# A change to a kernel

A Trainium2 kernel in raw Bass. Each change is traced through the code before it is run; then its result is given, and at the end why.

## The inputs

From the reference program:

~~~python
D_MODEL = 1024
BATCH = 1
SEQ = 1024
DEPTH = 1
DEC_BATCH = 8
DEC_SEQ = 1
PAST_LEN = 8192
PAGE_SIZE = 128
CHUNK = 128
A_HEADS = 8
A_WIDTH = D_MODEL
A_HEAD_DIM = A_WIDTH // A_HEADS
POOL_WINDOWS = (2, 4, 8, 16)
POOL_GROUPS = len(POOL_WINDOWS)
B_WIDTH = D_MODEL // 2
B_GROUP_DIM = B_WIDTH // POOL_GROUPS
B_OUT_GROUP = D_MODEL // POOL_GROUPS
W_MAX = max(POOL_WINDOWS)
POOL_STATE = W_MAX - 1
PROJ_COLS = 2 * A_WIDTH + B_WIDTH + 2 * D_MODEL
N_EXPERT_GROUPS = 4
EXPERTS_PER_GROUP = 8
N_EXPERTS = N_EXPERT_GROUPS * EXPERTS_PER_GROUP
TOP_K_IN_GROUP = 2
D_EXPERT = 128
N_MOD = 6
EPS = 1e-6
kernel_name = "hybrid_chunkgmlp_pool_hmoe_step"
_drawn_inputs = setup_inputs
def setup_inputs(seed: int = 0) -> dict:
    key = jax.random.key(seed)
    ks = jax.random.split(key, 32)
    f32 = jnp.float32
    nrm = lambda k, shape, s: jax.random.normal(k, shape, f32) * s
    gain = lambda k, shape: 1.0 + 0.1 * jax.random.normal(k, shape, f32)
    L = DEPTH
    return {
        "x_prompt": nrm(ks[0], (BATCH, SEQ, D_MODEL), 1.0),
        "x_sample": nrm(ks[1], (DEC_BATCH, DEC_SEQ, D_MODEL), 1.0),
        "c_prompt": nrm(ks[2], (BATCH, D_MODEL), 1.0),
        "c_sample": nrm(ks[3], (DEC_BATCH, D_MODEL), 1.0),
        "state_pool": nrm(ks[4], (L, DEC_BATCH, POOL_STATE, B_WIDTH), 1.0),
        "w_ada": nrm(ks[5], (L, D_MODEL, N_MOD * D_MODEL), 0.3 * D_MODEL ** -0.5),
        "b_ada": nrm(ks[6], (L, N_MOD * D_MODEL), 0.02),
        "g_pre_mix": gain(ks[7], (L, D_MODEL)),
        "g_post_mix": gain(ks[8], (L, D_MODEL)),
        "g_pre_ffn": gain(ks[9], (L, D_MODEL)),
        "g_post_ffn": gain(ks[10], (L, D_MODEL)),
        "w_in": nrm(ks[11], (L, D_MODEL, PROJ_COLS), D_MODEL ** -0.5),
        "ln_v_g": gain(ks[12], (L, A_WIDTH)),
        "ln_v_b": nrm(ks[13], (L, A_WIDTH), 0.02),
        "w_spatial": nrm(ks[14], (L, A_HEADS, CHUNK, CHUNK), CHUNK ** -0.5),
        "b_spatial": gain(ks[15], (L, A_HEADS, CHUNK)),
        "w_pool": nrm(ks[16], (L, POOL_GROUPS, B_GROUP_DIM, B_OUT_GROUP), B_GROUP_DIM ** -0.5),
        "pool_scale": gain(ks[17], (L, D_MODEL)),
        "w_out": nrm(ks[18], (L, D_MODEL, D_MODEL), D_MODEL ** -0.5),
        "w_router_grp": nrm(ks[19], (L, D_MODEL, N_EXPERT_GROUPS), D_MODEL ** -0.5),
        "b_router_grp": nrm(ks[20], (L, N_EXPERT_GROUPS), 0.01),
        "w_router_exp": nrm(ks[21], (L, D_MODEL, N_EXPERTS), D_MODEL ** -0.5),
        "b_router_exp": nrm(ks[22], (L, N_EXPERTS), 0.01),
        "w_exp_gate": nrm(ks[23], (L, N_EXPERTS, D_MODEL, D_EXPERT), D_MODEL ** -0.5),
        "w_exp_up": nrm(ks[24], (L, N_EXPERTS, D_MODEL, D_EXPERT), D_MODEL ** -0.5),
        "w_exp_down": nrm(ks[25], (L, N_EXPERTS, D_EXPERT, D_MODEL), D_EXPERT ** -0.5),
    }
def setup_inputs(seed=0):
    import zlib
    import numpy as np
    out = dict(_drawn_inputs(seed))
    spreads = {}
    factors = {'g_post_ffn': 3.259,
     'ln_v_b': 2.774,
     'b_spatial': 2.685,
     'b_router_grp': 5.039,
     'b_router_exp': 4.071}
    for name, (base, spread) in spreads.items():
        noise = np.random.default_rng([zlib.crc32(name.encode()), seed]).standard_normal(out[name].shape)
        drawn = base * np.exp(spread * noise) if base else spread * noise
        out[name] = __import__('jax').numpy.asarray(drawn.astype(out[name].dtype))
    for name, factor in factors.items():
        out[name] = (out[name] * factor).astype(out[name].dtype)
    return out
~~~

## The kernel

This version passes the check below. Parts that the changes do not touch are left out, as marked.

~~~python
from contextlib import ExitStack
import concourse.bass as bass
from concourse import mybir
F32 = mybir.dt.float32
F32R = mybir.dt.float32r
BF16 = mybir.dt.bfloat16
U32 = mybir.dt.uint32
ALU = mybir.AluOpType
ACT = mybir.ActivationFunctionType
AX_X = mybir.AxisListType.X
P = 128
EPS = 1e-6
PAST_ALL = 1 << 20
def wait(eng, sem, value):
    if isinstance(value, int) and value <= 0:
        return
    eng.wait_ge(sem, value)
def wait_apart(eng, sem, value, passed):
    eng.wait_ge(sem, value)
    eng.sem_inc(passed, 1)
def wait_apart_if(eng, sem, value, passed):
    if isinstance(value, int) and value <= 0:
        return
    wait_apart(eng, sem, value, passed)
def run_steps(eng, step, first, last, loop_from, loop_to, many=2):
    assert (loop_to - loop_from) % many == 0
    for q in range(first, loop_from):
        step(q, q % many, q // many, False)
    with eng.Fori(0, (loop_to - loop_from) // many) as i:
        for s in range(many):
            q0 = loop_from + s
            step(i * many + q0, q0 % many, i + q0 // many, True)
    for q in range(loop_to, last):
        step(q, q % many, q // many, False)
# ... lines 35 to 45 left out
def trunk_step(nc, x_prompt, x_sample, c_prompt, c_sample, state_pool, w_ada, b_ada, g_pre_mix,
# ... lines 47 to 50 left out
    _, SEQ, D = x_prompt.shape
    NS = x_sample.shape[0]
    KD = D // P
    NT = SEQ // P
    TOK = SEQ + NS
    NC = NS + 1
    PRM = NS
    AW = D
# ... lines 59 to 70 left out
    NE = w_exp_gate.shape[1]
    FE = w_exp_gate.shape[3]
# ... lines 73 to 76 left out
    h2_dram = nc.dram_tensor("h2", [TOK, D], F32).ap()
    list_dram = nc.dram_tensor("token_lists", [SLOTS * NE, 2], U32).ap()
    out_dram = nc.dram_tensor("expert_outs", [2 * TOK, D], F32).ap()
    merged_dram = nc.dram_tensor("merged", [KD, P, SEQ], F32).ap()
    with ExitStack() as ctx:
        def sem(name):
# ... lines 83 to 89 stand in the diff
        ident = keep("ident", [P, P], F32)
        vecT = keep("vecT", [P, NMOD + 5 * KD], F32)
        cT = keep("cT", [P, KD, NC], F32)
        modT = keep("modT", [P, NMOD, NC], F32)
        A1T = keep("A1T", [P, KD, NC], F32)
# ... lines 95 to 108 left out
        rowsT = keep("rowsT", [P, 4, KD, NC], F32)
        sel = keep("sel", [NC, P], F32)
# ... lines 111 to 117 left out
        gix = keep("gix", [P, 8], U32)
# ... lines 119 to 123 left out
        eix = keep("eix", [P, 8], U32)
# ... lines 125 to 140 left out
        pos = keep("pos", [P, 2], F32)
        lrow = [keep(f"lrow{i}", [P, 1], U32) for i in range(2)]
        tid = keep("tid", [P, 1], F32)
# ... lines 144 to 150 stand in the diff
        ms2 = keep("ms2", [P, 4], F32)
        rs2 = keep("rs2", [P, 4], F32)
        big = Place(nc, keep.end, END)
        hT_hi = big("hT_hi", [P, KD, TOK], F32R)
        lo_at = big.at
        hT_lo = big("hT_lo", [P, KD, TOK], F32R)
        early = Place(nc, lo_at, big.at)
        adaV = early("adaV", [P, 4, KD, 256], F32)
        v = Place(nc, big.at, END)
        wv_hi = v("wv_hi", [P, KD, AW], F32R)
        wv_lo = v("wv_lo", [P, KD, AW], F32R)
        wv_raw = v("wv_raw", [P, 2, AW], F32)
# ... lines 163 to 171 left out
        c9 = early("c9", [NC, D], F32)
        sc9 = early("sc9", [NC, D], F32)
# ... lines 174 to 179 left out
        dT = f("dT", [P, NG, TOK], F32)
# ... lines 181 to 208 left out
        rws = w("rws", [NC, 4, D], F32)
# ... lines 210 to 225 left out
        RING = 8
        e = Place(nc, ring_at, moe_at)
        wgu = [e(f"wgu{i}", [P, 2, KD, FE], F32) for i in range(RING)]
        wd = [e(f"wd{i}", [P, D], F32) for i in range(RING)]
        e = Place(nc, moe_at, END)
# ... lines 231 to 238 stand in the diff
        f1 = e("f1", [P, 2, D], F32)
        ff = e("ff", [P, 2, D], F32)
        fj = e("fj", [P, D], F32)
        fo = e("fo", [P, 2, D], F32)
        PS = ctx.enter_context(nc.psum_tensor("PS", [P, 8, 512], F32))
# ... lines 244 to 280 left out
        hg_in = sems("hg_in", HG)
        we_in = sems("we_in", RING)
        hg_tr = sem("hg_tr")
        hgT_a = sem("hgT_a")
        hgT_b = sem("hgT_b")
# ... lines 286 to 293 stand in the diff
        o_in = sem("o_in")
        o_gather = sem("o_gather")
        o_pe = sem("o_pe")
        o_act = sem("o_act")
        o_dve = sem("o_dve")
# ... lines 299 to 307 left out
        pool_passed = sem("pool_passed")
        sp_tr = sem("sp_tr")
        vfs_in = sems("vfs_in", 2)
        small_in = sem("small_in")
# ... lines 312 to 330 left out
        w_hi_k = sem("w_hi_k")
        w_lo_k = sem("w_lo_k")
# ... lines 333 to 372 left out
        CH = 256
        CPM = CH // P
        NADA_V = 2 * D // CH
        NADA_F = NMOD // CPM - NADA_V
# ... lines 377 to 390 left out
        def f_over(eng):
            eng.wait_ge(blk_mm, NG + 3 * HD)
            eng.wait_ge(yb_mm, HD + TWO)
            eng.wait_ge(mod_made, NADA_V + HD)
# ... lines 395 to 400 left out
        def _(sp):
            def ada_chunk(n, slot, ring):
                wait(sp, ada_mm, n - 3)
                sp.dma_start(ring[:, slot], w_ada_k[:, :, bass.ds(n * CH, CH)]).then_inc(ada_in[slot], 16)
            def x_tile(q, par, half, looped):
# ... lines 406 to 408 left out
                else:
                    sp.dma_start(xbuf[:, par, :], xp[bass.ds(q - 1, 1)].rearrange("a p d -> p (a d)")
                                 ).then_inc(x_in[par], 16)
            def v_store(q, par, looped):
                wait(sp, v_made, q + 1)
                if not looped and q == 0:
                    sp.dma_start(chunk_v[0, :, 0, :], vg[0:NS, par, :]).then_inc(v_out[par], 16)
# ... lines 416 to 430 stand in the diff
                if looped or q >= 3:
                    v_store(q - 3, 1 - par, looped)
            run_steps(sp, step, 2, NQ + 3, 4, 8)
# ... lines 434 to 443 left out
            for g in range(NG):
                load_block(g, g % 3, bass.ds(WCOL["p"] + g * P, P))
            def f_step(q, par, half, looped):
                for j, part in enumerate(("u", "ga", "gb")):
                    load_block(q * 3 + (NG + j), (NG + j) % 3, bass.ds(q * P + WCOL[part], P))
                sp.wait_ge(mix_mm, q + 1)
                sp.dma_start(vf[:, par], v_dram[:, :, bass.ds(q * P, P)].rearrange("t p c -> p t c")
                             ).then_inc(vf_in[par], 16)
                sp.dma_start(vfs[:, par], chunk_v[0, :, 0, bass.ds(q * P, P)]).then_inc(vfs_in[par], 16)
                sp.wait_ge(yb_mm, q + 1)
                sp.dma_start(wpl[:, par], w_pool[0, bass.ds(half, 1), :, par * P:(par + 1) * P]
                             .rearrange("g c o -> c (g o)")).then_inc(wpl_in[par], 16)
                for a in range(2):
                    ada_chunk(q * 2 + (NADA_V + a), 2 * par + a, adaF)
            run_steps(sp, f_step, 0, HD, 0, HD - 2)
# ... lines 459 to 462 left out
            for k in range(KD):
                wait(sp, w_lo_k, KD + k - 1 if k >= 2 else 0)
                sp.dma_start(wo_raw[:, k % 2, :], w_out[0, k * P:(k + 1) * P, :]).then_inc(w_in_rows[k % 2], 16)
            def load_x(q, par, looped):
# ... lines 467 to 469 left out
                else:
                    sp.dma_start(xw[:, par, :], xp[bass.ds(q - 1, 1)].rearrange("a p d -> p (a d)")
                                 ).then_inc(x_in[par], 16)
            def load_m(q, par, looped):
                wait(sp, ht_lo_made, q + (NQ - 1) if looped or q >= 2 else 0)
                sp.dma_start(mt[:, par], merged_dram[:, :, bass.ds((q - 1) * P, P)]
                             .rearrange("k p t -> p k t")).then_inc(mt_in[par], 16)
            def store_h2(q, par, looped):
                r = rows_of(q, looped)
                sp.wait_ge(h2_made, q + 1)
                dst = h2_dram[SEQ:TOK, :] if r == NS else (
                    h2_dram[0:SEQ, :].rearrange("(t p) d -> t p d", p=P)[bass.ds(q - 1, 1)]
# ... lines 482 to 491 left out
            run_steps(sp, w_step, 0, NQ + 1, 2, 8)
            sp.wait_ge(y_mm, NQ)
            sp.wait_ge(ht_lo_made, 2 * NQ)
            def load_expert(n, s, uses, looped):
                wait(sp, down_mm, n - (RING - 1))
                one = bass.ds(n, 1)
                sp.dma_start(wgu[s][:, 0], w_exp_gate[0, one].rearrange("a (p k) f -> p (a k) f", k=KD)
                             ).then_inc(we_in[s], 16)
                sp.dma_start(wgu[s][:, 1], w_exp_up[0, one].rearrange("a (p k) f -> p (a k) f", k=KD)
# ... lines 501 to 505 left out
            sp.dma_start(lst[:, :], LISTS[0:P, :]).then_inc(lst_in, 16)
            for n in range(1, RING):
                load_expert(n, n, 0, False)
            run_steps(sp, load_expert, RING, NE, RING, NE, RING)
            sp.wait_ge(down_mm, NE)
            sp.wait_ge(cnt_made, 2)
            for par in range(2):
                sp.wait_ge(eo_out[par], ROWS_OUT)
            fullest = sp.value_load(most_u[0:1, 0:1], min_val=0, max_val=TOK)
            with sp.If(fullest > P):
                with sp.Fori(1, NQ) as c:
                    with sp.Fori(0, NE) as x:
                        one = bass.ds(x, 1)
                        sp.dma_start(idx[0][:, :], LISTS[bass.ds(c * P, P), bass.ds(x * 2, 2)]).then_inc(o_in, 16)
                        sp.dma_start(wgu[0][:, 0], w_exp_gate[0, one].rearrange("a (p k) f -> p (a k) f", k=KD)
                                     ).then_inc(o_in, 16)
                        sp.dma_start(wgu[0][:, 1], w_exp_up[0, one].rearrange("a (p k) f -> p (a k) f", k=KD)
# ... lines 523 to 537 left out
            def store_y(q, par, half, looped):
# ... lines 539 to 543 left out
                else:
                    sp.dma_start(y_prompt[0, bass.ds((q - 1) * P, P), :], fo[:, par, :]).then_inc(y_out[par], 16)
            run_steps(sp, store_y, 0, NQ, 1, NQ - 2)
# ... lines 547 to 552 left out
        def _(pool):
            pool.memset(ident[:, :], 0.0).then_inc(consts, 1)
            pool.wait_ge(consts, 1)
            pool.affine_select(out=ident[:, :], in_=ident[:, :], compare_op=ALU.not_equal, fill=1.0,
# ... lines 557 to 576 left out
            def root(n, src, tmp, scale, made, tmp_made, out, out_made):
                wait_apart(pool, made, n + 1, pool_passed)
                pool.tensor_scalar(tmp, src, scale, EPS, ALU.mult, ALU.add).then_inc(tmp_made, 1)
# ... lines 580 to 588 left out
            def keep_h(q, par, looped):
                wait(pool, ht_lo_made, q + 1)
                if not looped and q == 0:
                    for src, dst in ((ht_hi, hT_hi), (ht_lo, hT_lo)):
                        pool.tensor_copy(dst[:, :, SEQ:TOK], src[par][:, :, 0:NS].bitcast(F32)).then_inc(hT_kept, 1)
                else:
                    at = bass.ds((q - 1) * P, P)
# ... lines 596 to 606 left out
            run_steps(pool, step, 0, NQ + 2, 4, 8)
# ... lines 608 to 611 left out
            def f_step(q, par, half, looped):
                pool.wait_ge(mg_made, q + 1)
                pool.dma_start(merged_dram[bass.ds(q, 1)].rearrange("a p t -> p (a t)"),
                               mg[:, par, :]).then_inc(mg_out[par], 16)
            run_steps(pool, f_step, 0, HD, 0, HD - 2)
# ... lines 617 to 624 left out
            def scatter(q, looped):
                r = rows_of(q, looped)
                wait_apart(pool, slot_made, q + 1, pool_passed)
                for k in range(2):
                    pool.indirect_dma_start(list_dram, bass.IndirectOffsetOnAxis(lrow[k][0:r, :], 0),
# ... lines 630 to 637 left out
            run_steps(pool, w_step, 0, NQ + 3, 4, 8)
# ... lines 639 to 641 left out
            for t in hg:
                z = pool.memset(t[:, :], 0.0)
            z.then_inc(hg_zero, 1)
# ... lines 645 to 672 stand in the diff
            for par in range(2):
                pool.wait_ge(eo_out[par], ROWS_OUT)
            fullest = pool.value_load(most_u[0:1, 0:1], min_val=0, max_val=TOK)
            with pool.If(fullest > P):
                with pool.Fori(1, NQ) as c:
                    with pool.Fori(0, NE) as x:
                        m = (c - 1) * NE + x
                        wait_apart(pool, o_in, m * 64 + 64, pool_passed)
# ... lines 681 to 687 stand in the diff
                        wait_apart(pool, o_out, m * 16 + 16, pool_passed)
            def f_root(q, par, looped):
                r = rows_of(q, looped)
                root(q + 2 * NQ, ss[0:r, par:par + 1], ms[0:r, par:par + 1], 1.0 / D, sum_made, sum_mean,
                     rstd[0:r, par:par + 1], sum_root)
# ... lines 693 to 700 stand in the diff
                act.dma_start(vecs[VEC[n]:VEC[n] + KD, :], g.rearrange("o (k p) -> (o k) p", p=P)
                              ).then_inc(vec_in, 16)
            act.wait_ge(consts, 3)
# ... lines 704 to 712 left out
            act.wait_ge(small_in, 32)
            act.activation(sc9[:, :], c9[:, :], ACT.Silu).then_inc(c_silu, 1)
            def x_norm(q, par, half, looped):
                rows = NS if not looped and q == 0 else P
                wait(act, x_in[par], half * 16 + 16)
                wait(act, xT_made, q)
                act.activation(xn[0:rows, :], xbuf[0:rows, par, :], ACT.Square,
                               accum_out=ss[0:rows, par:par + 1]).then_inc(sum_made, 1)
                wait(act, sum_root, q + 1)
                act.activation(xn[0:rows, :], xbuf[0:rows, par, :], ACT.Copy,
                               scale=rstd[0:rows, par:par + 1]).then_inc(x_normed, 1)
# ... lines 724 to 729 left out
            def v_gelu_of(q, par, half, looped):
                rows = NS if not looped and q == 0 else P
                wait(act, v_mm, q + 1)
                wait(act, v_out[par], half * 16)
                act.activation(vg[0:rows, par, :], banks(2 + 2 * par, 2)[0:rows, :], ACT.Gelu_apprx_tanh
                               ).then_inc(v_gelu, 1)
            x_norm(0, 0, 0, False)
            x_norm(1, 1, 0, False)
            for k in range(KD):
                act.wait_ge(w_in_rows[k % 2], 16 * (k // 2 + 1))
                act.activation(wv_hi[:, k, :], wv_raw[:, k % 2, :], ACT.Copy).then_inc(w_hi_k, 1)
            def step(q, par, half, looped):
                if looped or q >= 2:
                    v_gelu_of(q - 2, par, half - 1, looped)
                if looped or q < NQ:
                    h_high(q, par, looped)
                if looped or 1 <= q < NQ - 1:
                    x_norm(q + 1, 1 - par, half + par, looped)
            run_steps(act, step, 0, NQ + 2, 4, 8)
# ... lines 749 to 777 left out
            run_steps(act, f_step, 0, HD, 0, HD - 2)
# ... lines 779 to 786 left out
            for k in range(KD):
                act.wait_ge(w_in_rows[k % 2], 16 * (KD // 2 + k // 2 + 1))
                act.activation(wo_hi[:, k, :], wo_raw[:, k % 2, :], ACT.Copy).then_inc(w_hi_k, 1)
# ... lines 790 to 797 left out
            def y_square(q, par, looped):
                r = rows_of(q, looped)
                wait_apart(act, y_mm, q + 1, passed)
                act.activation(x2[0:r, bass.ds(q, 1), :].rearrange("p a d -> p (a d)"), banks(2 * par, 2)[0:r, :],
                               ACT.Square, accum_out=ss2[0:r, par:par + 1]).then_inc(sum_made, 1)
            def x2_square(q, par, half, looped):
# ... lines 804 to 807 left out
                act.activation(h2[0:r, par, :], x2[0:r, bass.ds(q, 1), :].rearrange("p a d -> p (a d)"),
# ... lines 809 to 834 left out
            run_steps(act, w_step, 0, NQ + 3, 4, 8)
            act.wait_ge(lg_mm, NQ)
            def turned_b(n, s):
                par = s % 2
                act.wait_ge(hg_tr, n + 1)
                wait(act, gu_mm, n - 1)
                act.activation(hgT[par][:, 4:8, :].rearrange("p k n -> p (k n)"), PS[:, 1, :], ACT.Copy
                               ).then_inc(hgT_b, 1)
            def store_e(n, s, uses):
                par = s % 2
                act.wait_ge(down_mm, n + 1)
                wait(act, eo_out[par], uses * 16)
# ... lines 847 to 858 stand in the diff
            run_steps(act, e_step, 0, NE + 1, RING, NE - RING, RING)
            act.wait_ge(cnt_made, 2)
            fullest = act.value_load(most_u[0:1, 0:1], min_val=0, max_val=TOK)
# ... lines 862 to 869 stand in the diff
                wait_apart_if(act, f_made, q - 1, passed)
                act.activation(f1[0:r, par, :], yg[0:r, par, 0, :], ACT.Copy, scale=wts[0:r, bass.ds(q, 1), 0]
                               ).then_inc(f1_made, 1)
# ... lines 873 to 880 left out
            run_steps(act, end_step, 0, NQ, 2, 8)
        @block.vector
        def _(dve):
            dve.wait_ge(pre_tr, KD)
            dve.tensor_copy(cT[:, :, :].rearrange("p k n -> p (k n)"), PS[:, 6, 0:KD * NC]).then_inc(pre_cp, 1)
            dve.wait_ge(pre_tr, KD + 1)
            dve.tensor_copy(vecT[:, :], PS[:, 7, 0:NV]).then_inc(pre_cp, 1)
            def mod_chunks(n, many, bank):
                dve.wait_ge(ada_mm, n + many)
                rows = many * CPM
                at = bass.ds(n * CPM, rows)
                dve.tensor_tensor(modT[:, at, :],
                                  PS[:, bank, 0:rows * NC].rearrange("p (m n) -> p m n", n=NC),
                                  vecT[:, at].unsqueeze(2).to_broadcast([P, rows, NC]), ALU.add
                                  ).then_inc(mod_made, 1)
            dve.wait_ge(pre_cp, 2)
            for n in range(NADA_V):
                mod_chunks(n, 1, 2 + n % 4)
            dve.wait_ge(mod_made, NADA_V)
            dve.scalar_tensor_tensor(A1T[:, :, :], modT[:, KD:2 * KD, :], 1.0,
                                     vecT[:, VEC["pre_mix"]:VEC["pre_mix"] + KD].unsqueeze(2)
                                     .to_broadcast([P, KD, NC]), ALU.add, ALU.mult).then_inc(prep_made, 1)
            dve.tensor_scalar(psh[:, :], vecT[:, VEC["pool_scale"]:VEC["pool_scale"] + KD], 0.5, None,
                              ALU.mult).then_inc(prep_made, 1)
            dve.wait_ge(later_in, LATER)
            dve.wait_ge(consts, 2)
            dve.tensor_tensor(w00d[:, :, :], w00[:, :].unsqueeze(2).to_broadcast([NS, HD, NS]),
                              ident[0:NS, 0:NS].unsqueeze(1).to_broadcast([NS, HD, NS]), ALU.mult
                              ).then_inc(prep_made, 1)
            dve.reciprocal(invc[:, :], inv_n[:, :]).then_inc(prep_made, 1)
            for k in range(KD):
                dve.wait_ge(w_hi_k, k + 1)
                dve.tensor_tensor(wv_lo[:, k, :], wv_raw[:, k % 2, :], wv_hi[:, k, :].bitcast(F32),
                                  ALU.subtract).then_inc(w_lo_k, 1)
            dve.wait_ge(prep_made, 1)
            def h_of(q, par, looped):
                sample = not looped and q == 0
                cols = NS if sample else P
                sl = slice(0, NS) if sample else slice(PRM, PRM + 1)
# ... lines 920 to 922 left out
                dve.tensor_tensor(h[:, :, 0:cols], ps, A1T[:, :, sl].to_broadcast([P, KD, cols]), ALU.mult
# ... lines 924 to 928 left out
            def h_low(q, par, looped):
                cols = NS if not looped and q == 0 else P
                wait(dve, ht_hi_made, q + 1)
                dve.tensor_tensor(ht_lo[par][:, :, 0:cols], h[:, :, 0:cols],
                                  ht_hi[par][:, :, 0:cols].bitcast(F32), ALU.subtract).then_inc(ht_lo_made, 1)
# ... lines 934 to 941 left out
            def v_norm(q, par, looped):
# ... lines 943 to 945 left out
                dve.tensor_scalar(t, t, mv[0:rows, 0:1], vr[0:rows, :], ALU.subtract, ALU.mult
                                  ).then_inc(v_step, 1)
                dve.wait_ge(v_step, q * 2 + 1)
                dve.tensor_tensor(t, t, lng[0:rows, :], ALU.mult).then_inc(v_step, 1)
# ... lines 950 to 961 left out
            run_steps(dve, step, 0, NQ + 2, 4, 8)
# ... lines 963 to 970 left out
            def low(n, slot, hslot):
                dve.wait_ge(w_hi_made, n + 1)
                dve.tensor_tensor(w_lo[hslot][:, :, :], wraw[:, slot], w_hi[hslot][:, :, :].bitcast(F32),
                                  ALU.subtract).then_inc(w_lo_made, 1)
# ... lines 975 to 980 left out
            def pool_group(g):
# ... lines 982 to 993 left out
                link(dve.scalar_tensor_tensor(dst, at[:, 16:], 1.0 / w, src[:, 16:], ALU.mult, ALU.subtract))
                link(dve.tensor_tensor(fix[:, 0:w], at[:, 16:16 + w], invc[:, 0:w], ALU.mult))
                dve.tensor_tensor(dT[:, g, 0:w], fix[:, 0:w], src[:, 16:16 + w], ALU.subtract
# ... lines 997 to 1031 left out
            def f_step(q, par, half, looped):
# ... lines 1033 to 1056 left out
                dve.scalar_tensor_tensor(mg[:, par, :], yb1[:, :], psh[:, bass.ds(q, 1)], m0[:, :],
                                         ALU.mult, ALU.add).then_inc(mg_made, 1)
# ... lines 1059 to 1075 left out
            dve.wait_ge(mod_made, NADA_V + HD)
# ... lines 1077 to 1079 left out
            dve.tensor_tensor(rowsT[:, 3], modT[:, 5 * KD:6 * KD, :], g_["post_ffn"], ALU.mult).then_inc(rowsT_made, 1)
            f_over(dve)
            for a in range(4):
                dve.wait_ge(rows_tr, a + 1)
                dve.tensor_copy(rws[:, a, :], banks(2 * a, 2)[0:NC, :]).then_inc(rows_made, 1)
# ... lines 1085 to 1091 left out
            for k in range(KD):
                dve.wait_ge(w_hi_k, KD + k + 1)
                dve.tensor_tensor(wo_lo[:, k, :], wo_raw[:, k % 2, :], wo_hi[:, k, :].bitcast(F32),
                                  ALU.subtract).then_inc(w_lo_k, 1)
            def m_low(q, par, looped):
# ... lines 1097 to 1101 left out
                dve.tensor_tensor(mt_lo[par][:, :, 0:cols], src, mt_hi[par][:, :, 0:cols].bitcast(F32),
                                  ALU.subtract).then_inc(ht_lo_made, 1)
# ... lines 1104 to 1109 left out
            def residual(q, par, half, looped):
# ... lines 1111 to 1113 left out
                dve.scalar_tensor_tensor(yt[0:r, :], banks(2 * par, 2)[0:r, :], rs2[0:r, par:par + 1], g1,
                                         ALU.mult, ALU.mult).then_inc(y_scaled, 1)
# ... lines 1116 to 1118 left out
            def modulate(q, par, looped):
# ... lines 1120 to 1126 left out
                dve.scalar_tensor_tensor(out, turned(x2_at(q, r)), rs2[0:r, 2 + par:3 + par], a2,
                                         ALU.mult, ALU.mult).then_inc(h2_scaled, 1)
# ... lines 1129 to 1139 left out
            def route_of(q, looped):
# ... lines 1141 to 1149 left out
                link(dve.tensor_tensor(t32[0:r, :].rearrange("p (g e) -> p g e", e=EPG),
                                       lg[0:r, 8:NL].rearrange("p (g e) -> p g e", e=EPG),
                                       ohg[0:r, :].unsqueeze(2).to_broadcast([r, NGR, EPG]), ALU.mult))
# ... lines 1153 to 1156 left out
                link(dve.tensor_scalar(ngm[0:r, :], gtop[0:r, 0:1], -1.0, None, ALU.mult))
                link(dve.tensor_tensor(dm[0:r, :], etop[0:r, 1:2], etop[0:r, 0:1], ALU.subtract))
                link(dve.tensor_tensor(oh12[0:r, :, :], iota8[0:r, :].unsqueeze(1).to_broadcast([r, 2, 8]),
                                       ei[0:r, :].unsqueeze(2).to_broadcast([r, 2, 8]), ALU.is_equal))
                for j in range(2):
                    x = dve.tensor_tensor(m12[0:r, j, :].rearrange("p (g e) -> p g e", e=EPG),
                                          ohg[0:r, :].unsqueeze(2).to_broadcast([r, NGR, EPG]),
                                          oh12[0:r, j, :].unsqueeze(1).to_broadcast([r, NGR, EPG]), ALU.mult)
# ... lines 1165 to 1167 left out
                dve.scalar_tensor_tensor(eid[0:r, :], gid[0:r, :].to_broadcast([r, 2]), float(EPG), ei[0:r, :],
                                         ALU.mult, ALU.add).then_inc(eid_made, 1)
            def weights_of(q, looped):
# ... lines 1171 to 1177 left out
                dve.tensor_tensor(wts[0:r, bass.ds(q, 1), 0], rw[0:r, :], pg[0:r, :], ALU.mult).then_inc(route, 1)
                wait_apart(dve, route, q * RC + 16, passed)
                dve.tensor_tensor(wts[0:r, bass.ds(q, 1), 1], wts[0:r, bass.ds(q, 1), 0], e12[0:r, :], ALU.mult
                                  ).then_inc(wts_made, 1)
            def slots_of(q, looped):
                r = rows_of(q, looped)
                wait_apart(dve, pos_mm, q + 1, passed)
                dve.tensor_tensor(mp[0:r, :, :], PS[0:r, 7, 0:NE].unsqueeze(1).to_broadcast([r, 2, NE]),
                                  m12[0:r, :, :], ALU.mult).then_inc(mp_made, 1)
# ... lines 1187 to 1191 left out
                for j in range(2):
                    dve.tensor_scalar(tidu[0:r, j, 1:2], tid[0:r, :], 2.0, float(j), ALU.mult, ALU.add)
                dve.tensor_reduce(pos[0:r, :], mp[0:r, :, :], AX_X, ALU.add).then_inc(slot_step, 1)
                wait_apart(dve, slot_step, q * SC + 1, passed)
                for j in range(2):
                    z = dve.scalar_tensor_tensor(lrow[j][0:r, :], pos[0:r, j:j + 1], float(NE), eid[0:r, j:j + 1],
                                                 ALU.mult, ALU.add)
# ... lines 1199 to 1217 left out
            run_steps(dve, w_step, 0, NQ + 3, 4, 8)
# ... lines 1219 to 1222 left out
            def turned_a(n, s):
                par = s % 2
                dve.wait_ge(hg_tr, n + 1)
                wait(dve, gu_mm, n - 1)
# ... lines 1227 to 1241 stand in the diff
            with dve.If(fullest > P):
# ... lines 1243 to 1257 stand in the diff
                g2 = rws[0:NS, 3, :] if r == NS else G2b[:, :]
                dve.wait_ge(f1_made, q + 1)
                dve.wait_ge(x_in[par], half * 16 + (2 * X_IN[par] + 16))
                wait(dve, f_scaled, q - 1)
                dve.scalar_tensor_tensor(ff[0:r, par, :], yg[0:r, par, 1, :], wts[0:r, bass.ds(q, 1), 1],
                                         f1[0:r, par, :], ALU.mult, ALU.add).then_inc(f_made, 1)
                dve.wait_ge(sum_root, q + (2 * NQ + 1))
                wait(dve, y_out[par], half * 16)
                dve.scalar_tensor_tensor(fo[0:r, par, :], ff[0:r, par, :], rstd[0:r, par:par + 1], g2,
                                         ALU.mult, ALU.mult).then_inc(f_scaled, 1)
                dve.wait_ge(f_scaled, q + 1)
                dve.tensor_tensor(fo[0:r, par, :], fo[0:r, par, :], x2_at(q, r), ALU.add).then_inc(fo_made, 1)
            run_steps(dve, end_step, 0, NQ, 2, 8)
        @block.tensor
        def _(pe):
            pe.wait_ge(consts, 2)
            pe.wait_ge(c_silu, 1)
            for k in range(KD):
                pe.transpose(PS[:, 6, k * NC:(k + 1) * NC], sc9[:, k * P:(k + 1) * P], ident[0:NC, 0:NC]
                             ).then_inc(pre_tr, 1)
            pe.wait_ge(vec_in, 16 * 6)
            pe.transpose(PS[:, 7, 0:NV], vecs[:, :], ident[0:NV, 0:NV]).then_inc(pre_tr, 1)
            def ada_chunk(slot, ring, uses, bank, col):
                pe.wait_ge(ada_in[slot], uses * 16 + 16)
                for m in range(CPM):
                    at = col + m * NC
                    for k in range(KD):
                        mm = pe.matmul(PS[:, bank, at:at + NC], ring[:, slot, k, m * P:(m + 1) * P],
                                       cT[:, k, :], start=(k == 0), stop=(k == KD - 1))
                mm.then_inc(ada_mm, 1)
            def x_turn(q, looped):
# ... lines 1289 to 1291 left out
                for k in range(KD):
                    mm = pe.transpose(banks(0, 2)[:, k * rows:(k + 1) * rows], xn[0:rows, k * P:(k + 1) * P],
                                      ident[0:rows, 0:rows])
                mm.then_inc(xT_made, 1)
            def v_of(q, par, looped):
# ... lines 1297 to 1299 left out
                for half in range(2):
# ... lines 1301 to 1303 left out
                    for k in range(KD):
                        for a, b in ((ht_hi, wv_hi), (ht_hi, wv_lo), (ht_lo, wv_hi)):
# ... lines 1306 to 1310 left out
            for n in range(NADA_V):
                wait(pe, mod_made, n - 3)
                ada_chunk(n % 4, adaV, n // 4, 2 + n % 4, 0)
            x_turn(0, False)
            pe.wait_ge(w_lo_k, KD)
# ... lines 1316 to 1319 left out
            run_steps(pe, step, 1, NQ + 1, 2, 8)
            pe.wait_ge(fc_in, 48)
            pe.wait_ge(v_gelu, NQ)
            for g in range(NG):
                mm = pe.transpose(PS[:, 4, g * NS * PST:(g + 1) * NS * PST], spr[:, g * P:(g + 1) * P],
                                  ident[0:NS * PST, 0:NS * PST])
            mm.then_inc(sp_tr, 1)
            pe.wait_ge(ws_masked, 1)
            for b, bank in ((0, 5), (1, 7)):
                for j in range(4):
                    mm = pe.transpose(PS[:, bank, j * P:(j + 1) * P], ws[:, 4 * b + j, :], ident[:, :])
                mm.then_inc(ws_tr, 1)
            def project(n, hslot, region, smp_at):
                pe.wait_ge(w_lo_made, n + 1)
                for k in range(KD):
                    for j, (a, b) in enumerate(((w_hi, hT_hi), (w_hi, hT_lo), (w_lo, hT_hi))):
# ... lines 1336 to 1339 left out
                        mm = pe.matmul(PS[:, S_BANK, smp_at], a[hslot][:, k, :], b[:, k, SEQ:TOK],
# ... lines 1341 to 1350 left out
            for g in range(NG):
                mm = pe.transpose(PS[0:PST, 4, g * P:(g + 1) * P], ptail[:, g, :], ident[:, :])
            mm.then_inc(tail_tr, 1)
            for g in range(NG):
                mm = pe.transpose(PS[0:NS, 5, g * P:(g + 1) * P], psm[:, g, :], ident[:, :])
# ... lines 1356 to 1363 left out
            def f_step(q, par, half, looped):
# ... lines 1365 to 1371 left out
                for t in range(NT):
                    pe.matmul(banks(REGION["mix"], 2)[:, t * P:(t + 1) * P], vf[:, par, t, :],
                              wsT[:, bass.ds(q, 1), :].rearrange("p a i -> p (a i)"), start=True, stop=True)
                pe.matmul(PS[:, S_BANK, bass.ds(q * NS + SMP["mix"] * KD * NS, NS)], vfs[:, par, :],
                          w00d[:, bass.ds(q, 1), :].rearrange("p a i -> p (a i)"), start=True, stop=True
# ... lines 1377 to 1381 left out
                for j in range(2):
                    pe.matmul(PS[:, REGION["yb"] + j, :], wpl[:, par, :],
                              dT[:, bass.ds(half, 1), j * 512:(j + 1) * 512].rearrange("p a n -> p (a n)"),
                              start=True, stop=True)
                pe.matmul(PS[:, S_BANK, bass.ds(q * NS + SMP["yb"] * KD * NS, NS)], wpl[:, par, :],
                          dT[:, bass.ds(half, 1), SEQ:TOK].rearrange("p a n -> p (a n)"),
                          start=True, stop=True).then_inc(yb_mm, 1)
                pe.wait_ge(mod_made, q + NADA_V)
                for a in range(2):
                    ada_chunk(2 * par + a, adaF, half + NADA_V // 4, MOD_BANK, a * CPM * NC)
            run_steps(pe, f_step, 0, HD, 0, HD - 2)
# ... lines 1393 to 1396 left out
            for a in range(4):
                for k in range(KD):
                    mm = pe.transpose(banks(2 * a, 2)[0:NC, k * P:(k + 1) * P], rowsT[:, a, k, :], ident[:, :])
# ... lines 1400 to 1407 left out
            def y_half(q, par, half, looped):
                r = rows_of(q, looped)
                n = 0
                for k in range(KD):
                    if half == 0 and not looped and q == 0:
                        pe.wait_ge(w_lo_k, KD + k + 1)
# ... lines 1414 to 1418 left out
            def h2_turn(q, par, looped):
# ... lines 1420 to 1422 left out
                for k in range(KD):
                    mm = pe.transpose(banks(4, 2)[:, k * r:(k + 1) * r], h2[0:r, par, k * P:(k + 1) * P],
                                      ident[0:r, 0:r])
# ... lines 1426 to 1458 left out
            run_steps(pe, w_step, 0, NQ + 3, 4, 8)
# ... lines 1460 to 1462 left out
            def turn_in(n, s, uses):
                par = s % HG
                pe.wait_ge(hg_in[par], uses * 16 + 16)
                wait(pe, hgT_a, n)
                wait(pe, hgT_b, n)
# ... lines 1468 to 1476 stand in the diff
                                   start=True, stop=True)
                mm.then_inc(down_mm, 1)
            def e_step(n, s, oct_, looped):
                par = s % 2
                if looped or n < NE:
                    pe.wait_ge(hgT_a, n + 1)
# ... lines 1483 to 1500 stand in the diff
            pe.wait_ge(ysb_made, NE)
            fullest = pe.value_load(most_u[0:1, 0:1], min_val=0, max_val=TOK)
            with pe.If(fullest > P):
                with pe.Fori(1, NQ) as c:
                    with pe.Fori(0, NE) as x:
                        m = (c - 1) * NE + x
                        pe.wait_ge(o_gather, m * 16 + 16)
                        for k in range(KD):
# ... lines 1509 to 1523 stand in the diff
                        mm.then_inc(o_pe, 1)
_INS = ["x_prompt", "x_sample", "c_prompt", "c_sample", "state_pool", "w_ada", "b_ada", "g_pre_mix",
# ... lines 1526 to 1548 left out
~~~

## The check

Each version is built for the chip and then run in the instruction-level simulator with its race detector on. The run must end, and the outputs must be finite and agree with the reference within bounds. A version can fail by a data race, a semaphore race, a deadlock, NaN or inf, wrong values, a read of memory that it has not written, or a refusal by the build. The simulator fills memory that was never written with NaN and refuses most reads of bytes that still belong to an earlier tile.

## Change 1, to the kernel above

~~~diff
--- before.py
+++ after.py
@@ -83,7 +83,7 @@
             return ctx.enter_context(nc.semaphore(name))
         def sems(name, n):
             return [sem(f"{name}{i}") for i in range(n)]
-        HG = 4
+        HG, IX = 4, 8
         BASE = (nc.sbuf_base + 31) // 32 * 32
         END = nc.sbuf_usable_end // 32 * 32
         keep = Place(nc, BASE, BASE + 14336)
@@ -144,7 +144,7 @@
         tidu = keep("tidu", [P, 2, 2], U32)
         none_u = keep("none_u", [P, NQ * NE * 2], U32)
         lst = keep("lst", [P, NE, 2], U32)
-        idx = [keep(f"idx{i}", [P, 2], U32) for i in range(HG)]
+        idx = [keep(f"idx{i}", [P, 2], U32) for i in range(IX)]
         most = keep("most", [P, 1], F32)
         most_u = keep("most_u", [P, 1], U32)
         ss2 = keep("ss2", [P, 4], F32)
@@ -231,8 +231,7 @@
         hg = [e(f"hg{i}", [P, D], F32) for i in range(HG)]
         hgT = [e(f"hgT{i}", [P, KD, P], F32) for i in range(2)]
         ysb = e("ysb", [P, 2, D], F32)
-        sil = e("sil", [P, 2, FE], F32)
-        actv = e("actv", [P, 2, FE], F32)
+        sil = e("sil", [P, 2, P], F32)
         actT = e("actT", [P, 2, P], F32)
         e = Place(nc, ring_at, moe_at)
         yg = e("yg", [P, 2, 2, D], F32)
@@ -286,8 +285,6 @@
         gu_mm = sem("gu_mm")
         silu_made = sem("silu_made")
         act_made = sem("act_made")
-        act_tr = sem("act_tr")
-        actT_made = sem("actT_made")
         down_mm = sem("down_mm")
         ysb_made = sem("ysb_made")
         eo_out = sems("eo_out", 2)
@@ -416,15 +413,17 @@
                 else:
                     sp.dma_start(v_dram[bass.ds(q - 1, 1)].rearrange("a p d -> p (a d)"),
                                  vg[:, par, :]).then_inc(v_out[par], 16)
+            sp.dma_start(c9[0:NS, :], c_sample).then_inc(small_in, 16)
+            sp.dma_start(c9[NS:NC, :], c_prompt).then_inc(small_in, 16)
             for n in range(4):
                 ada_chunk(n, n % 4, adaV)
             x_tile(0, 0, 0, False)
             x_tile(1, 1, 0, False)
-            for n in range(4, NADA_V):
-                ada_chunk(n, n % 4, adaV)
             for k in range(KD):
                 wait(sp, w_lo_k, k - 1)
                 sp.dma_start(wv_raw[:, k % 2, :], w_in_k[:, k, AW:2 * AW]).then_inc(w_in_rows[k % 2], 16)
+                if k % 2:
+                    ada_chunk(4 + k // 2, k // 2, adaV)
             def step(q, par, half, looped):
                 if looped or q < NQ:
                     x_tile(q, par, half, looped)
@@ -645,28 +644,26 @@
             pool.wait_ge(hg_zero, 1)
             pool.wait_ge(lst_in, 16)
             def gather(n, s, oct_):
-                par = s % HG
-                if not isinstance(n, int) or n >= HG:
-                    wait_apart(pool, eo_out[s % 2], (n // 2 - (HG // 2 - 1)) * 16 if isinstance(n, int)
-                               else oct_ * (16 * RING // 2) + 16 * (s // 2 - (HG // 2 - 1)), pool_passed)
-                pool.tensor_copy(idx[par][:, :], lst[:, bass.ds(n, 1), :].rearrange("p a b -> p (a b)")
+                wait_apart_if(pool, eo_out[s % 2], oct_ * (16 * RING // 2) + 16 * (s // 2 - (IX // 2 - 1)), pool_passed)
+                pool.tensor_copy(idx[s % IX][:, :], lst[:, bass.ds(n, 1), :].rearrange("p a b -> p (a b)")
                                  ).then_inc(idx_made, 1)
                 wait_apart_if(pool, hg_tr, n - (HG - 1), pool_passed)
                 wait_apart(pool, idx_made, n + 1, pool_passed)
-                pool.indirect_dma_start(hg[par][:, :], None, h2_dram,
-                                        bass.IndirectOffsetOnAxis(idx[par][:, 0:1], 0),
-                                        bounds_check=TOK - 1, oob_is_err=False).then_inc(hg_in[par], 16)
+                pool.indirect_dma_start(hg[s % HG][:, :], None, h2_dram,
+                                        bass.IndirectOffsetOnAxis(idx[s % IX][:, 0:1], 0),
+                                        bounds_check=TOK - 1, oob_is_err=False).then_inc(hg_in[s % HG], 16)
             def answer(n, s):
                 wait_apart(pool, ysb_made, n + 1, pool_passed)
-                pool.indirect_dma_start(out_dram, bass.IndirectOffsetOnAxis(idx[s % HG][:, 1:2], 0),
+                pool.indirect_dma_start(out_dram, bass.IndirectOffsetOnAxis(idx[s % IX][:, 1:2], 0),
                                         ysb[:, s % 2, :], None,
                                         bounds_check=2 * TOK - 1, oob_is_err=False).then_inc(eo_out[s % 2], 16)
+            LAG = 4
             def e_step(n, s, oct_, looped):
                 if looped or n < NE:
                     gather(n, s, oct_)
-                if looped or n >= 2:
-                    answer(n - 2, s + RING - 2)
-            run_steps(pool, e_step, 0, NE + 2, RING, NE, RING)
+                if looped or n >= LAG:
+                    answer(n - LAG, s + RING - LAG)
+            run_steps(pool, e_step, 0, NE + LAG, RING, NE, RING)
             pool.wait_ge(cnt_made, 2)
             for j in range(HG):
                 pool.wait_ge(hg_in[j], 16 * (NE // HG))
@@ -681,7 +678,7 @@
                         pool.indirect_dma_start(hg[0][:, :], None, h2_dram,
                                                 bass.IndirectOffsetOnAxis(idx[0][:, 0:1], 0),
                                                 bounds_check=TOK - 1, oob_is_err=False).then_inc(o_gather, 16)
-                        wait_apart(pool, o_dve, m * 4 + 4, pool_passed)
+                        wait_apart(pool, o_dve, m * 3 + 3, pool_passed)
                         pool.indirect_dma_start(out_dram, bass.IndirectOffsetOnAxis(idx[0][:, 1:2], 0),
                                                 ysb[:, 0, :], None,
                                                 bounds_check=2 * TOK - 1, oob_is_err=False).then_inc(o_out, 16)
@@ -693,8 +690,6 @@
             run_steps(pool, lambda q, par, half, looped: f_root(q, par, looped), 0, NQ, 1, NQ)
         @block.scalar
         def _(act):
-            act.dma_start(c9[0:NS, :], c_sample).then_inc(small_in, 16)
-            act.dma_start(c9[NS:NC, :], c_prompt).then_inc(small_in, 16)
             act.dma_start(vecs[0:NMOD, :], b_ada.rearrange("o (m p) -> (o m) p", p=P)).then_inc(vec_in, 16)
             for n, g in (("pre_mix", g_pre_mix), ("post_mix", g_post_mix), ("pre_ffn", g_pre_ffn),
                          ("post_ffn", g_post_ffn), ("pool_scale", pool_scale)):
@@ -847,12 +842,12 @@
                 act.activation(ysb[:, par, :], banks(5, 2), ACT.Copy).then_inc(ysb_made, 1)
             def e_step(n, s, oct_, looped):
                 par = s % 2
+                if looped or n + 1 < NE:
+                    turned_b(n + 1, s + 1)
                 if looped or n < NE:
                     act.wait_ge(gu_mm, n + 1)
                     wait(act, act_made, n - 1)
-                    act.activation(sil[:, par, :], PS[:, 2 + par, 0:FE], ACT.Silu).then_inc(silu_made, 1)
-                if looped or n + 1 < NE:
-                    turned_b(n + 1, s + 1)
+                    act.activation(sil[:, par, :], PS[:, 2 + par, 0:P], ACT.Silu).then_inc(silu_made, 1)
                 if looped or n >= 1:
                     store_e(n - 1, s + 1, oct_ * (RING // 2) + (s - 1) // 2)
             turned_b(0, 0)
@@ -862,8 +857,8 @@
             with act.If(fullest > P):
                 with act.Fori(1, NQ) as c:
                     with act.Fori(0, NE) as x:
-                        act.wait_ge(o_pe, ((c - 1) * NE + x) * 4 + 2)
-                        act.activation(sil[:, 0, :], PS[:, 2, 0:FE], ACT.Silu).then_inc(o_act, 1)
+                        act.wait_ge(o_pe, ((c - 1) * NE + x) * 3 + 2)
+                        act.activation(sil[:, 0, :], PS[:, 2, 0:P], ACT.Silu).then_inc(o_act, 1)
             def f1_of(q, par, half, looped):
                 r = rows_of(q, looped)
                 wait_apart(act, x_in[par], half * 16 + (2 * X_IN[par] + 16), passed)
@@ -1227,15 +1222,12 @@
                 dve.tensor_copy(hgT[par][:, 0:4, :].rearrange("p k n -> p (k n)"), PS[:, 0, :]).then_inc(hgT_a, 1)
             def e_step(n, s, oct_, looped):
                 par = s % 2
-                dve.wait_ge(silu_made, n + 1)
-                wait(dve, act_tr, n - 1)
-                dve.tensor_tensor(actv[:, par, :], PS[:, 2 + par, FE:2 * FE], sil[:, par, :], ALU.mult
-                                  ).then_inc(act_made, 1)
                 if looped or n + 1 < NE:
                     turned_a(n + 1, s + 1)
-                dve.wait_ge(act_tr, n + 1)
+                dve.wait_ge(silu_made, n + 1)
                 wait(dve, down_mm, n - 1)
-                dve.tensor_copy(actT[:, par, :], PS[:, 4, 0:P]).then_inc(actT_made, 1)
+                dve.tensor_tensor(actT[:, par, :], PS[:, 2 + par, P:2 * P], sil[:, par, :], ALU.mult
+                                  ).then_inc(act_made, 1)
             turned_a(0, 0)
             run_steps(dve, e_step, 0, NE, RING, NE - RING, RING)
             fullest = dve.value_load(most_u[0:1, 0:1], min_val=0, max_val=TOK)
@@ -1243,15 +1235,13 @@
                 with dve.Fori(1, NQ) as c:
                     with dve.Fori(0, NE) as x:
                         m = (c - 1) * NE + x
-                        dve.wait_ge(o_pe, m * 4 + 1)
+                        dve.wait_ge(o_pe, m * 3 + 1)
                         dve.tensor_copy(hgT[0][:, :, :].rearrange("p k n -> p (k n)"), banks(0, 2)
                                         ).then_inc(o_dve, 1)
                         dve.wait_ge(o_act, m + 1)
-                        dve.tensor_tensor(actv[:, 0, :], PS[:, 2, FE:2 * FE], sil[:, 0, :], ALU.mult
+                        dve.tensor_tensor(actT[:, 0, :], PS[:, 2, P:2 * P], sil[:, 0, :], ALU.mult
                                           ).then_inc(o_dve, 1)
-                        dve.wait_ge(o_pe, m * 4 + 3)
-                        dve.tensor_copy(actT[:, 0, :], PS[:, 4, 0:P]).then_inc(o_dve, 1)
-                        dve.wait_ge(o_pe, m * 4 + 4)
+                        dve.wait_ge(o_pe, m * 3 + 3)
                         dve.tensor_copy(ysb[:, 0, :], banks(5, 2)).then_inc(o_dve, 1)
             def end_step(q, par, half, looped):
                 r = rows_of(q, looped)
@@ -1468,9 +1458,15 @@
                 for k in range(KD):
                     mm = pe.transpose(banks(0, 2)[:, k * P:(k + 1) * P], hg[par][:, k * P:(k + 1) * P], ident[:, :])
                 mm.then_inc(hg_tr, 1)
+            def gate_up(hgt, wgu_, bank):
+                for j in range(2):
+                    for k in range(KD):
+                        mm = pe.matmul(PS[:, bank, j * P:(j + 1) * P], wgu_[:, j, k, :], hgt[:, k, :],
+                                       start=(k == 0), stop=(k == KD - 1))
+                return mm
             def down(n, s):
                 par, slot = s % 2, s % RING
-                pe.wait_ge(actT_made, n + 1)
+                pe.wait_ge(act_made, n + 1)
                 wait(pe, ysb_made, n)
                 for half in range(2):
                     mm = pe.matmul(PS[:, 5 + half, :], actT[:, par, :], wd[slot][:, half * 512:(half + 1) * 512],
@@ -1483,18 +1479,11 @@
                     pe.wait_ge(hgT_b, n + 1)
                     pe.wait_ge(we_in[s], oct_ * 48 + 48)
                     wait(pe, act_made, n - 1)
-                    for k in range(KD):
-                        mm = pe.matmul(PS[:, 2 + par, 0:2 * FE], hgT[par][:, k, :], wgu[s][:, :, k, :],
-                                       start=(k == 0), stop=(k == KD - 1))
-                    mm.then_inc(gu_mm, 1)
+                    gate_up(hgT[par], wgu[s], 2 + par).then_inc(gu_mm, 1)
                 if looped or n + 1 < NE:
                     turn_in(n + 1, s + 1, oct_ * (RING // HG) + (s + 1) // HG)
                 if looped or n >= 1:
                     down(n - 1, (s - 1) % RING)
-                if looped or n < NE:
-                    pe.wait_ge(act_made, n + 1)
-                    wait(pe, actT_made, n)
-                    pe.transpose(PS[:, 4, 0:P], actv[:, par, :], ident[:, :]).then_inc(act_tr, 1)
             turn_in(0, 0, 0)
             run_steps(pe, e_step, 0, NE + 1, RING, NE - RING, RING)
             pe.wait_ge(cnt_made, 2)
@@ -1509,15 +1498,10 @@
                             mm = pe.transpose(banks(0, 2)[:, k * P:(k + 1) * P], hg[0][:, k * P:(k + 1) * P],
                                               ident[:, :])
                         mm.then_inc(o_pe, 1)
-                        pe.wait_ge(o_dve, m * 4 + 1)
+                        pe.wait_ge(o_dve, m * 3 + 1)
                         pe.wait_ge(o_in, m * 64 + 64)
-                        for k in range(KD):
-                            mm = pe.matmul(PS[:, 2, 0:2 * FE], hgT[0][:, k, :], wgu[0][:, :, k, :],
-                                           start=(k == 0), stop=(k == KD - 1))
-                        mm.then_inc(o_pe, 1)
-                        pe.wait_ge(o_dve, m * 4 + 2)
-                        pe.transpose(PS[:, 4, 0:P], actv[:, 0, :], ident[:, :]).then_inc(o_pe, 1)
-                        pe.wait_ge(o_dve, m * 4 + 3)
+                        gate_up(hgT[0], wgu[0], 2).then_inc(o_pe, 1)
+                        pe.wait_ge(o_dve, m * 3 + 2)
                         for half in range(2):
                             mm = pe.matmul(PS[:, 5 + half, :], actT[:, 0, :], wd[0][:, half * 512:(half + 1) * 512],
                                            start=True, stop=True)
~~~

### Trace

1. Hunks in order:
 - `HG, IX = 4, 8`, and `idx` grows from 4 to 8 tensors of [P, 2] U32.
 - `sil` becomes [P, 2, P]; `actv` is dropped; `actT` stays.
 - Semaphores `act_tr` and `actT_made` are dropped.
 - SP: the two `c9` loads (`small_in`) arrive first; w_ada chunks 4..7 (`adaV`, `ada_in`, gated by `ada_mm`) move into the `wv_raw` loop (gated by `w_lo_k`).
 - Pool: `gather` uses idx[s % 8] and hg[s % 4]; `answer` lags by 4; the overflow path waits for `o_dve` at 3 per trip.
 - ACT: the `c9` loads leave; `turned_b` comes before the Silu; Silu reads PS[:, 2 + par, 0:P].
 - DVE: `turned_a` comes first; the product goes straight to `actT`; overflow counts change from 4 to 3.
 - PE: `gate_up` swaps operands into bank 2+par; the transpose into bank 4 goes; overflow counts become 3.

2. idx space and slots. Four more [P, 2] U32 tensors are 32 data bytes per partition in `keep`; the total cannot be formed because the other entries are left out. In `gather`, slot n % 8 was last read by answer(n-8), the (n//2 - 3)th on its parity. The wait is `oct_ * 64 + 16 * (s // 2 - 3)`. At n=0..7 it is -48..0 and is skipped. At n=8 it is 64-48 = 16, answer(0). At n=17 (oct 2, s 1) it is 128-48 = 80, five odd answers: 1, 3, 5, 7, 9. At n=31 it is 192+0 = 192, twelve odd answers through 23. Each count matches slot reuse.

3. Lag of 4. `answer(n - LAG, s + RING - LAG)` at n=8, s=0 gives answer(4, 4): idx[4], ysb parity 0. Tail n=32..35 gives s+4 = 4..7, answers 28..31. Could Pool and ACT block each other? store_e(n-1) needs answer(n-3), issued at Pool step n+1 after gather(n+1), whose waits are `hg_tr` at n-2 and answer(n-7). PE reaches turn_in(n-3) in step n-4. answer(n-4) needs `ysb_made` n-3, which PE and ACT reach in their step n-3 with gather(n-2) already issued. No cycle there. One parity never has two answers in flight, because store_e waits for `eo_out` first.

4. `gate_up`. The stationary operand is wgu_[:, j, k, :], K=128 by FE=128; the moving one is hgt[:, k, :], 128 by 128. The result is [FE, tokens], gate in columns 0:128 and up in 128:256 of a single bank, 1 KiB of 2 KiB. Does the second group's start spoil the first? The Trainium skill's PSUM page says that first_mm clears the bits and leaves the data, and group 0 is finished by then, so gate sums survive. The product [FE, tokens] is the orientation that `down` takes as stationary. The values hold.

5. Waits that went with the transpose. actT[par] for n is rewritten after `down_mm` n-1, that is down(n-2), the last reader of that parity. down(n) now waits for `act_made` n+1. gate_up(n) waits for `act_made` n-1, so both readers of bank 2+par, Silu and product of n-2, are over. turned_a/b(n+1) wait for `gu_mm` n, gate_up(n-1). turned_b(n+1) ahead of Silu(n) needs only `hg_tr` n+2, from turn_in(n+1), which PE issues after gate_up(n) with no need of Silu(n). This closes.

6. Overflow counts. o_pe per trip: transposes 1, gate_up 2, down 3. o_dve: hgT 1, actT 2, ysb 3. The waits 3m+1, 3m+2 and 3m+3 agree on all engines printed. Part of SP's trip is left out and is not judged.

7. The `c9` loads. SP issues both with 16 each on `small_in`; ACT waits for 32 before Silu writes `sc9`. Same bytes, same total, no producer lost.

8. SP's w_ada order. `NADA_V = 2 * D // CH` = 2048/256 = 8. Chunks 0..3 are issued, then the loop:
 - k=0: `wait(sp, w_lo_k, -1)` is skipped; wv_raw[0].
 - k=1: value 0, skipped; wv_raw[1]; `ada_chunk(4 + 0, 0)`, waits for `ada_mm` 1.
 - k=2: `wait(sp, w_lo_k, 1)`, a real wait.
 - k=3: only here comes chunk 5; k=5 chunk 6; k=7 chunk 7.
 The slots k//2 = 0..3 equal n % 4, so addressing is right. Can `w_lo_k` reach 1 while chunks 5..7 are unissued?

9. The producer of `w_lo_k` is DVE's `wv_lo` subtraction. On DVE's stream it stands behind `for n in range(NADA_V): mod_chunks(n, 1, 2 + n % 4)`, and each call begins `dve.wait_ge(ada_mm, n + many)`, so n=5 needs `ada_mm` 6. Then comes `dve.wait_ge(mod_made, NADA_V)`. The stretch from `pre_cp` 2 to the `w_lo_k` increment is printed without a gap, and the diff does not touch it.

10. PE's side: `for n in range(NADA_V)` calls `ada_chunk(n % 4, adaV, n // 4, ...)`, which waits for `ada_in[1]` at 1*16+16 = 32 when n=5. ada_in[1] holds 16 from chunk 1; the other 16 come from chunk 5 on SP. With chunks 0..4 consumed, `ada_mm` stops at 5 and DVE stands in mod_chunks(5) for 6. SP stands at k=2 for `w_lo_k` 1. ACT's `wv_hi` work for k=0,1 proceeds but increments only `w_hi_k`. The other `w_lo_k` increments printed are for `wo_lo`, much later on DVE. The ring SP -> DVE -> PE -> SP has no exit.

11. Weighing. The expert rework closes on its printed counts. The cycle of steps 8 to 10 depends on no timing or data and is met in the prologue, before any normalised row is used. The forecast is a hang: SP waiting for w_lo_k, DVE for ada_mm, PE for ada_in[1].

Verdict before the run: it deadlocks (chance of passing: 2 in 100).

### Result

The version deadlocked.

~~~text
DeadlockException: Deadlock detected!
simulate(): machine quiescent with 57 timeline(s) still parked — deadlock:
  core 0 I-1578: parked on SemWait { wait: SyncWait { sync_type: semaphore, id: 195, ant_name: Some("xT_made"), wait_mode: sem_ge_imm, wait_value: Some(1), wait_reg: None }, receive_overhead_ns: 8 }
  core 0 I-235: parked on SemWait { wait: SyncWait { sync_type: semaphore, id: 204, ant_name: Some("w_lo_k"), wait_mode: sem_ge_imm, wait_value: Some(1), wait_reg: None }, receive_overhead_ns: 0 }
  core 0 I-2446: parked on SemWait { wait: SyncWait { sync_type: semaphore, id: 187, ant_name: Some("ada_mm"), wait_mode: sem_ge_imm, wait_value: Some(6), wait_reg: None }, receive_overhead_ns: 7 }
[cut]
~~~

## Trying a fix

Steps 8 to 10 found this ring: I-235's `w_lo_k` 1 is SP at k=2, and I-2446's `ada_mm` 6 is `mod_chunks(5, ...)`. I-1578's `xT_made` 1 fits ACT in `x_norm(1, ...)`, also behind PE. The repair tried here issues chunks 5..7 before k=2.

~~~diff
--- before.py
+++ after.py
@@ -423,6 +423,7 @@
                 wait(sp, w_lo_k, k - 1)
                 sp.dma_start(wv_raw[:, k % 2, :], w_in_k[:, k, AW:2 * AW]).then_inc(w_in_rows[k % 2], 16)
-                if k % 2:
-                    ada_chunk(4 + k // 2, k // 2, adaV)
+                if k < 2:
+                    for a in range(2):
+                        ada_chunk(4 + 2 * k + a, 2 * k + a, adaV)
             def step(q, par, half, looped):
                 if looped or q < NQ:
~~~

Chunks 4 and 5 follow k=0, chunks 6 and 7 follow k=1, in slots 0..3. Their waits are for `ada_mm` 1 to 4, which chunks 0..3 supply, so SP owes nothing when it first waits for `w_lo_k`. No byte, count or slot changes. The remaining risk is a fault in the expert rework that the hang hid; its printed waits close, with some lines left out. Chance of passing: 90 in 100.

The patched version passed the check.

The run confirms that the prologue hang is gone and that no second fault fails the check; the patched version was not run on a chip. The patch cures the fault by issue order alone, with no wait added or loosened. It gives up the spread of chunks 5 to 7 over k=3, 5 and 7. Issuing chunks 4 to 7 ahead of the `wv_raw` loop, as before the change, would also break the ring.

## Why change 1 failed

The deciding rule is one of order: each engine's queue obeys its waits in order, and a load that stands behind a wait cannot help to satisfy it. A second ring shares the fault: `x_norm(1, 1, 0, False)` stands on ACT ahead of the `wv_hi` copies, and PE reaches `x_turn(0, False)` only after all 8 chunks. In the kernel before the change SP issued chunks 4 to 7 ahead of the `wv_raw` loop, which protected both orders. A chip would hang too (not run).

The trace in hindsight. Steps 8 to 10 decided it, and the ring through SP, DVE and PE is real. Step 10 is false where it says "ACT's `wv_hi` work for k=0,1 proceeds": `x_norm(1, 1, 0, False)` stands first and waits for PE's first `x_turn`, which follows its eight `ada_chunk` calls, so neither copy runs and `w_hi_k` is 0. The trace thus missed a second ring; moving only the DVE subtraction would still have hung. The patched version opens both rings, because the chunks no longer stand behind a `w_lo_k` wait. Its pass also agrees with the counts of steps 2 to 6 for the expert rework. Step 6 left part of SP's overflow trip unjudged because its lines are left out, and nothing printed shows whether the run entered that path.

To carry over. When a load is moved into a loop gated by a later semaphore, follow every engine that must raise that semaphore, or one that its increment waits for in turn, from its first instruction on, and list each wait ahead of the increment; more than one may depend on the moved load.
